# A change to a kernel

A Trainium2 kernel in raw Bass. Each change is traced through the code before it is run; then its result is given, and at the end why.

## The inputs

From the reference program:

~~~python
D_MODEL = 1024
BATCH = 1
SEQ = 512
DEPTH = 2
N_MIXERS = 2
EPS = 1e-6
NEG_INF = -1e30
HG_HEADS = 8
HG_DK = 128
HG_DV = D_MODEL // HG_HEADS
HG_CHUNK = 64
NSA_HEADS = 16
NSA_KV = 4
NSA_GROUP = NSA_HEADS // NSA_KV
NSA_HD = D_MODEL // NSA_HEADS
CMP_LEN = 32
CMP_STRIDE = 16
SEL_LEN = 64
SEL_TOPK = 16
WINDOW = 512
Q_BLOCK = 32
FORCED_SCORE = 1e4
D_FF = 2816
CONV_W = 3
DEPTH_2 = 1
D_MIX = D_MODEL
ATT_WIDTH = D_MIX // 2
POOL_WIDTH = D_MIX - ATT_WIDTH
HEAD_DIM = 64
N_HEADS = ATT_WIDTH // HEAD_DIM
IDX_HEADS = 4
IDX_DIM = 64
IDX_ROPE_DIM = 32
INDEX_TOPK = 256
POOL_WINDOWS = (2, 4, 8, 16)
N_POOL_GROUPS = len(POOL_WINDOWS)
POOL_CH = POOL_WIDTH // N_POOL_GROUPS
ROPE_THETA = 10000.0
NORM_EPS = 1e-6
Q_BLOCK_2 = 128
IN_SPLITS = (ATT_WIDTH, ATT_WIDTH, ATT_WIDTH, IDX_HEADS * IDX_DIM, IDX_DIM, IDX_HEADS, POOL_WIDTH)
IN_COLS = sum(IN_SPLITS)
_drawn_inputs = setup_inputs
def setup_inputs(seed=0):
    out = dict(first_inputs(seed))
    for name, value in second_inputs(seed + 1).items():
        if name != "x":
            out[name + "_2"] = value
    return out
def setup_inputs(seed=0):
    import zlib
    import numpy as np
    out = dict(_drawn_inputs(seed))
    spreads = {}
    factors = {'norm_mix': 4.153,
     'norm_ffn': 4.608,
     'hg_gnorm': 6.855,
     'nsa_cmp_pe': 4.018,
     'ffn_conv_b': 6.146,
     'ffn1_norm_2': 4.722,
     'mix_norm_2': 4.058,
     'q_norm_2': 8.0,
     'k_norm_2': 8.0,
     'ffn2_norm_2': 7.487,
     'pool_scale_2': 2.713}
    for name, (base, spread) in spreads.items():
        noise = np.random.default_rng([zlib.crc32(name.encode()), seed]).standard_normal(out[name].shape)
        drawn = base * np.exp(spread * noise) if base else spread * noise
        out[name] = __import__('jax').numpy.asarray(drawn.astype(out[name].dtype))
    for name, factor in factors.items():
        out[name] = (out[name] * factor).astype(out[name].dtype)
    return out
~~~

## The kernel

This version passes the check below. Parts that the changes do not touch are left out, as marked.

~~~python
import numpy as np
import concourse.bass as bass
import concourse.mybir as mybir
F32 = mybir.dt.float32
F32R = mybir.dt.float32r
I32 = mybir.dt.int32
ALU = mybir.AluOpType
ACT = mybir.ActivationFunctionType
AX = mybir.AxisListType
P = 128
S = 512
D = 1024
# ... lines 13 to 24 left out
def constants():
    p = np.arange(P)[:, None]
    cols, at = [], {}
    def put(name, a):
        a = np.asarray(a, np.float32).reshape(P, -1)
        at[name] = (sum(c.shape[1] for c in cols), a.shape[1])
        cols.append(a)
# ... lines 32 to 53 left out
    return np.concatenate(cols, 1), at
# ... lines 55 to 58 left out
    def up(self, key, by=1):
        self.n += by
        assert (self.name, key) not in self.found, (self.name, key)
        self.found[self.name, key] = self.n
        return self.sem, by
# ... lines 64 to 67 left out
    def at(self, key):
        if not self.table:
            return self.sem, 1
        return self.sem, self.table[self.name, key]
class Lane:
    def __init__(self, e):
        self.e, self.passed = e, {}
    def wait_ge(self, sem, value):
        if self.passed.get(sem.name, 0) < value:
            self.e.wait_ge(sem, value)
            self.passed[sem.name] = value
SIGNALS = """
unit_multiplied vec_turned x_turned x_squares_summed mod_summed feature_sum
hg_scores hg_turned hg_states_in hg_out head_sum
dsa_scores dsa_turned dsa_out heads_turned
nsa_scores nsa_turned nsa_pair nsa_out pe_turned c_hidden c_value c_scores_by_key c_scores c_turned gates_turned index_heads index_scores pool_mixed out_turned
nsa_exp nsa_kept_act c_gate c_key_high c_kept c_exp c_probs
# ... lines 85 to 91 stand in the diff
squares_added
nsa_bias nsa_scaled key_twice c_zero c_bias c_less c_scaled
w_low_pool dsa_scaled
hg_key hg_total gated_g rotated_q rotated_k pool_step
silu hid_high
mod_rows mod_rows_kept squares_by_vector final_step hid_scaled pool_mean
first_copied up_part pool_sum feature_made
""".split()
class Kernel:
    def __init__(self, nc, io, const_at, table):
        self.nc, self.io, self.const_at = nc, io, const_at
        self.found = {}
        sem = lambda name: Signal(nc, name, table, self.found)
# ... lines 105 to 118 left out
    def sb(self, name, shape, dt=F32, at=None):
        size = int(np.prod(shape[1:])) * 4
        if at is None:
            at = self.free
            self.free += (size + LINE - 1) // LINE * LINE
        assert at + size <= self.nc.sbuf_usable_end, (name, at + size)
        return self.nc.alloc_sbuf_tensor_at(name, shape, dt, offset=at)
    def memory(self):
        nc, sb = self.nc, self.sb
# ... lines 128 to 132 left out
        self.h_at = self.free
# ... lines 134 to 144 left out
        self.ps = nc.alloc_psum_tensor("ps", [P, 8, S], F32)
        self.eps, self.lb, self.oml = self.small[:, 0:1], self.small[:, 8:16], self.small[:, 16:24]
        self.mod_rows = sb("mod_rows", [P, 1024], at=self.h_at)
# ... lines 148 to 154 left out
        at = ar + 81920 + 5 * 512
# ... lines 156 to 161 left out
        self.hid_lo = sb("hid_lo", [P, KF, S], F32R, at=ar + KF * 2048)
        self.cb = [sb(f"cb{j}", [P, S], at=ar + (2 * KF + j) * 2048) for j in range(2)]
        self.nq = sb("nsa_q", [P, 16, S], F32R, at=ar)
        self.nk = sb("nsa_k", [P, 8, S], F32R, at=ar + 32768)
        self.nk_lo = sb("nsa_k_lo", [P, 8, S], F32R, at=self.m_at + 12288)
        self.nc_kv = sb("nsa_ckv", [P, 2, 5, S], at=ar + 49152)
        self.nv = sb("nsa_v", [P, TT, S], at=ar + 69632)
        self.gate = sb("nsa_gate", [P, TT, 48], at=ar + 77824)
        self.w1 = sb("nsa_w1", [P, 2, 16, 64], at=ar + 78848)
        self.w2 = self.small[:, 64:128]
        self.pe_rows = self.small[0:64, 192:256]
        at = [self.m_at]
        def tmp(name, shape, dt=F32):
            t = sb(name, shape, dt, at=at[0])
# ... lines 176 to 183 stand in the diff
        assert at[0] <= self.m_at + 12288
        self.gT = self.c_sT[0:48, :]
        self.n_pT = [sb(f"nsa_pT{j}", [P, 1280], at=ar + 49152 + j * 5120) for j in range(2)]
        self.n_p = [sb(f"nsa_p{j}", [P, 1280], at=ar + (59392, 64512, 78848)[j]) for j in range(3)]
        self.spc = sb("c_p", [P, S], at=ar + 83968)
        st = sb("nsa_stat", [P, 256], at=ar + 86016)
        self.n_mx, self.n_rs, self.n_rec = (st[:, 16 * j:16 * j + 12].rearrange("p (a t) -> p a t", a=3) for j in range(3))
        self.cm, self.rc, self.fc = (st[:, 64 + 16 * j:80 + 16 * j] for j in range(3))
        self.n_b = [sb(f"nsa_b{j}", [P, S], at=ar + 87040 + j * 2048) for j in range(2)]
        self.c_pT = sb("c_pT", [P, S], at=ar + 94208)
        self.tq, self.tk, self.tv = (sb(f"dsa_{n}", [P, TT, S], at=ar + j * 8192) for j, n in enumerate("qkv"))
        self.relu = [sb(f"relu{j}", [P, S], at=ar + j * 2048) for j in range(4)]
        self.d_p = [sb(f"dsa_p{j}", [P, 1280], at=ar + j * 5120) for j in range(3)]
        self.ti = sb("dsa_i", [P, TT, 324], at=ar + 24576)
# ... lines 198 to 214 left out
        self.out_tok = sb("out_tok", [P, TT, D], at=self.h_at)
# ... lines 216 to 253 left out
        io, at, used = self.io, {}, [0] * 4
# ... lines 255 to 270 left out
    def plan(self):
        io, self.unit = self.io, {}
# ... lines 273 to 283 left out
        def unit(width, fast=None, slots=SPL):
# ... lines 285 to 297 left out
        def k_tiles(w, cols):
            return lambda u: [(kk, slice(0, cols.stop - cols.start), w[(2 * u + kk) * P:(2 * u + kk + 1) * P, cols])
                              for kk in range(2)]
        def both(gate_w, up_w, f0):
            cols = slice(f0 * P, f0 * P + 256)
            return lambda u: [(slice(0, 2), slice(half * 256, half * 256 + 256),
                               w[2 * u * P:(2 * u + 2) * P, cols].rearrange("(kk p) c -> p kk c", p=P))
# ... lines 305 to 422 left out
def raw_free(K, e, key, before):
    if type(key) is tuple and key[1] == PLAIN_GROUPS:
        e.wait_ge(*K["unit_multiplied"].at(K.unit[key[0], 0] - 1))
# ... lines 426 to 433 left out
def sync_program(K):
    nc, sp = K.nc, K.sp
    def weights(n):
        key, slot, pieces = K.loads[n]
        raw_free(K, sp, key, K.raw_before[n])
        for kk, cols, src in pieces:
            two = K.w_raw[slot][:, :].rearrange("p (kk c) -> p kk c", kk=4 if type(key) is tuple else 2)
            nc.sync.dma_start(two[:, kk, cols], src).then_inc(*K.raw_landed[slot].more(key))
# ... lines 442 to 463 left out
    for half in halves_of("ffn_d"):
        for t in range(TT):
            cols = slice(half * 512, half * 512 + 512)
            sp.wait_ge(*K["out_copied"].at((t, half)))
            nc.sync.dma_start(out[:, t:t + 1, cols], K.out_tok[:, t:t + 1, cols]).then_inc(*K.out_stored.more("all"))
# ... lines 469 to 484 left out
    tensor_norm_rest(K, "nsa", 5)
# ... lines 486 to 521 left out
        ins = K.nc.tensor.matmul(K.ps[:, bank, n:n + 1], K.m_acc[:, slot, n * P:(n + 1) * P], K.ones[:, 0:1], start=True, stop=True)
# ... lines 523 to 533 left out
        ins = K.nc.tensor.transpose(K.ps[:, bank + n // 4, n % 4 * P:(n % 4 + 1) * P], K.mod_rows[:, n * P:(n + 1) * P], K.ident)
# ... lines 535 to 550 left out
        bank, total = (4 if tag == "ffn_c" else 0) + n, K.plain_sum[s]
        K.pe.wait_ge(*K["squares_by_vector"].at((s, 7)))
        K.pe.wait_ge(*K["x_new"].at((tag, norm_order(tag)[5])))
        ins = K.nc.tensor.matmul(K.ps[:, bank, :], K.ones, total[:, :], start=True, stop=True)
# ... lines 555 to 558 left out
def tensor_unit_products(K, tag, u, items, done=None, midway=None):
    n = 0
    for at, (out, lhsT, rhs, start, stop) in enumerate(items):
        if midway and 2 * at == len(items):
            midway()
        ins = K.nc.tensor.matmul(out, lhsT, rhs, start=start, stop=stop)
        last = at == len(items) - 1
        if last:
            ins.then_inc(*K["unit_multiplied"].up(u))
# ... lines 568 to 574 left out
def feature_items(K, u, banks, moving=None, count=KD, by_bank=False, first=0):
# ... lines 576 to 584 left out
def token_items(K, u, banks, width, by_bank=False, features=None, count=KD):
# ... lines 586 to 595 left out
def hid_items(K, u, n, banks, by_token, by_bank=False):
# ... lines 597 to 610 left out
def tensor_first_unit(K, h_tag, u0, banks, width=None):
# ... lines 612 to 629 left out
    ins.then_inc(*K["unit_multiplied"].up(u0))
def tensor_group(K, h_tag, u0, banks, width=None, beside=None, tag=None, midway=None, first=False):
# ... lines 632 to 640 left out
        at = (u0 + u, pairs[u])
# ... lines 642 to 668 left out
def summed_beside(K, e, n, gi, j):
    e.wait_ge(*(K["feature_sum"].at((("hg_in", n, gi), j)) if j < 3 else K["unit_multiplied"].at(K.unit["hg", n, gi] + 3)))
def tensor_hgrn_beside(K, i):
    pe, (n, gi, u) = K.pe, beside_levels(i)
    at, banks, before = K.unit["hg", n, gi] + u, range(4, 8), beside_levels(i - 1) if i else ("q", 1, 3)
# ... lines 674 to 678 left out
        ins = K.nc.tensor.matmul(out, lhsT, rhs, start=start, stop=stop)
        if u == 3 and index % 6 == 5 and index < 23:
            ins.then_inc(*K["feature_sum"].up((("hg_in", n, gi), index // 6)))
    ins.then_inc(*K["unit_multiplied"].up(at))
# ... lines 683 to 690 left out
def tensor_hgrn_mix(K):
# ... lines 692 to 744 left out
    def output(h):
# ... lines 746 to 752 left out
        else:
            pe.wait_ge(*K["squared"].at(("head", h - 2)))
# ... lines 755 to 761 left out
    def square_sum(h):
        pe.wait_ge(*K["squared"].at(("head", h)))
# ... lines 764 to 782 left out
        for after, fn in ((2, turn), (3, carry), (5, square_sum), (4, output)):
# ... lines 784 to 794 left out
    tile, at = K.decay_at[m] if m else (K.proj[:, 8:16, :].rearrange("p h t -> p (h t)"), 0)
# ... lines 796 to 811 left out
    at = K.unit[tag + "_out", gi] + u
# ... lines 813 to 820 left out
    before = PLAIN_BEFORE.get(tag)
# ... lines 822 to 838 left out
        tensor_group(K, tag, K.unit[tag, g], up_banks(tag, g), beside=beside if before and g == 0 else None,
                     first=g == 0 and not before)
# ... lines 841 to 881 left out
        before = PLAIN_BEFORE[tag]
# ... lines 883 to 888 left out
    before = {"ffn_a": "hg", "ffn_b": "nsa"}[tag]
# ... lines 890 to 899 left out
def tensor_fast_up(K, tag, emptied):
    pe, ps = K.pe, K.ps
    for g, product in fast_order():
        u, (_, feature, role) = K.unit[tag, g, product], PRODUCTS[product]
        bank, opens = fast_bank(tag, g, role), product in OPENING
# ... lines 905 to 923 left out
        ins.then_inc(*K["unit_multiplied"].up(u))
# ... lines 925 to 935 left out
def tensor_nsa_in(K):
# ... lines 937 to 942 left out
    def hidden(u):
        if u == 0:
            nsa_evac(K, pe, 0)
            nsa_evac(K, pe, 3)
            pe.wait_ge(*K["c_zero"].at(0))
            pe.wait_ge(*K["pe_kept"].at(0))
# ... lines 949 to 954 left out
    for gi in range(5):
# ... lines 956 to 960 left out
        else:
            nsa_evac(K, pe, gi - 2)
            if gi == 3:
                pe.wait_ge(*K["pe_kept"].at(0))
# ... lines 965 to 976 left out
ROW_AT = {3: 0, 2: 512, 0: 896, 1: 1024}
# ... lines 978 to 981 left out
def own_rows(head):
    return slice(64 * (head % 2), 64 * (head % 2) + 64)
# ... lines 984 to 989 left out
def tensor_nsa_mix(K):
    nc, pe = K.nc, K.pe
    def scores(u, slot):
        i, head, br = unit_of(u)
        if u:
            pe.wait_ge(*K["nsa_max"].at((u - 1, SLOTS[slot][-1])))
        for t in SLOTS[slot]:
            w, tok = (t + 1) * P, slice(t * P, (t + 1) * P)
            out = K.ps[:, score_bank(t), IN_SLOT[t]:IN_SLOT[t] + w]
            nc.tensor.matmul(out, K.nq[:, head, tok], K.nk[:, i + 4 * br, 0:w], start=True, stop=False)
            nc.tensor.matmul(out, K.nq[:, head, tok], K.nk_lo[:, i + 4 * br, 0:w], start=False, stop=True) \
# ... lines 1001 to 1010 left out
    def kept(u, bank):
        pe.wait_ge(*K["nsa_kept_vec" if bank == 5 else "nsa_kept_act"].at((u, bank)))
# ... lines 1013 to 1025 left out
    def compressed_values(p):
        i, j = p // 2, p % 2 * 2
        pe.wait_ge(*K["c_probs"].at(i))
        pe.wait_ge(*K["c_value_kept"].at(3))
        nc.tensor.matmul(K.ps[:, OUT_BANK, :], K.vbd[:, i, j:j + 2, :], K.c_pT[:, :], start=False, stop=True) \
            .then_inc(*K["nsa_pair"].up(p))
    def turn_gates():
        pe.wait_ge(*K["gates_kept"].at(0))
        for t in range(TT):
            ins = nc.tensor.transpose(K.ps[:, 5, t * 48:(t + 1) * 48], K.gT[:, t * P:(t + 1) * P], K.ident[0:48, 0:48])
        ins.then_inc(*K["gates_turned"].up(0))
    def compressed_keys():
        hs = K.c_hs
        pe.wait_ge(*K["c_hidden_out"].at(0))
        pe.wait_ge(*K["c_zero_vec"].at(0))
        for rows in (slice(0, 64), slice(64, P)):
            ins = nc.tensor.matmul(K.ps[rows, 6, 0:128], K.w2[0:64, :], hs[0:64, :, :], start=True, stop=True)
        for j in range(4):
            for gr in range(4):
                ins = nc.tensor.matmul(K.ps[32 * j:32 * j + 31, 6, 128 + gr * 64:192 + gr * 64], hs[64:P, gr, 0:31],
                                       K.w2[64:P, :], start=True, stop=True)
# ... lines 1047 to 1059 stand in the diff
            for t in range(TT):
                ins = nc.tensor.transpose(K.ps[:, 7, t * P:(t + 1) * P], K.c_sT[:, t * P:(t + 1) * P], K.ident)
            ins.then_inc(*K["c_scores"].up(i))
        elif step == 5:
            pe.wait_ge(*K["c_scaled"].at(i))
            for t in range(TT):
                ins = nc.tensor.transpose(K.ps[:, 7, t * P:(t + 1) * P], K.spc[:, t * P:(t + 1) * P], K.ident)
            ins.then_inc(*K["c_turned"].up(i))
    nsa_evac(K, pe, 2)
    nsa_evac(K, pe, 4)
    pe.wait_ge(*K["key_twice"].at((3, 1, 1)))
    for n in range(UNITS + 3):
        v = (n - 4) // 2 if n % 2 == 0 and n >= 4 else None
        if n < UNITS:
# ... lines 1074 to 1081 left out
            tensor_out_unit(K, "nsa", 0, 0)
        if n == 0:
            compressed_keys()
# ... lines 1085 to 1088 left out
        if n == 2:
            tensor_stay_busy(K, 1, 4)
            pe.wait_ge(*K["c_exp"].at("gates"))
            pe.wait_ge(*K["c_value_kept"].at(3))
# ... lines 1093 to 1100 left out
        if n == UNITS + 1:
            pe.wait_ge(*K["nsa_kept_act"].at((UNITS - 1, 6)))
            pe.wait_ge(*K["nsa_kept_vec"].at((UNITS - 1, 5)))
            pe.wait_ge(*K["c_probs"].at(3))
    for u in range(1, 4):
        tensor_out_unit(K, "nsa", 0, u)
    K.pe.wait_ge(*K["h_low"].at(("nsa_out", KD - 1)))
    for u in range(4):
        tensor_out_unit(K, "nsa", 1, u)
def dsa_evac(K, e, gi, n):
    e.wait_ge(*K["act_evac"].at(("dsa", gi, n)))
def tensor_dsa_in(K):
    nc, pe = K.nc, K.pe
    def index_heads():
        for n, (cols, rows) in enumerate(((slice(0, P), P), (slice(P, 2 * P), P), (slice(2 * P, 2 * P + 64), 64))):
            dsa_evac(K, pe, INDEX, n)
            pe.wait_ge(*K["rotated_v"].at("i"))
            for t in range(TT):
                ins = nc.tensor.transpose(K.ps[0:rows, n, t * P:(t + 1) * P], K.ti[:, t, cols], K.ident)
# ... lines 1120 to 1254 left out
        ins = K.nc.tensor.transpose(K.ps[:, n, j * P:(j + 1) * P], K.xT[:, half * 4 + j, t * P:(t + 1) * P], K.ident)
# ... lines 1256 to 1275 left out
def scalar_split(K, u):
# ... lines 1277 to 1280 left out
    if fast is not None and fast[2] in ADDED:
        act.wait_ge(*K["pool_sum"].at((*fast[:2], PRODUCTS[fast[2]][0])))
    elif fast is not None and fast[2] in WEIGHTS_IN:
# ... lines 1284 to 1286 left out
    if K.slot_before[u] is not None:
        act.wait_ge(*K["unit_multiplied"].at(K.slot_before[u]))
    K.nc.scalar.activation(K.half(K.hi(u), width), K.half(K.raw(u), width), ACT.Copy) \
        .then_inc(*K["w_high"].up(u))
def scalar_start(K):
# ... lines 1292 to 1299 left out
    for kt in range(KD):
        act.wait_ge(*K["x_turned"].at(kt))
        nc.scalar.activation(K.xT[:, kt, :], K.ps[:, kt % 4, :], ACT.Copy).then_inc(*K["x_in"].up(kt))
# ... lines 1303 to 1329 left out
def scalar_norm_apply(K, tag, h_tag, bias, need=None):
# ... lines 1331 to 1336 left out
        K.nc.scalar.activation(hi, t, ACT.Identity, bias=bias(kt)).then_inc(*K["h_high"].up((h_tag, kt)))
# ... lines 1338 to 1341 left out
def scalar_norm(K, tag, h_tag, bias, need=None):
    scalar_rstd(K, tag)
    scalar_norm_apply(K, tag, h_tag, bias, need)
def plain_tile_free(K, e, tag, kt):
    if tag == "dsa":
        e.wait_ge(*K["unit_multiplied"].at(K.unit["dsa_out", HALVES[1]] + OUT_PAIRS["dsa"].index(kt // 2)))
def scalar_plain_high(K, tag, n):
# ... lines 1349 to 1351 left out
    K.nc.scalar.activation(K.h_hi[:, kt, :], K.xT[:, kt, :], ACT.Copy, scale=K.plain_gain[tag][:, kt:kt + 1]) \
# ... lines 1353 to 1365 left out
    r, bank = (K.rstd_first if second else K.rstd_of[tag])[:, :], 4 if tag == "ffn_c" else 0
    scalar_ln_exp(K)
    act.wait_ge(*K["x_squares_summed"].at((s, "all")))
    ins = nc.scalar.activation(r, K.ps[:, bank, :], ACT.Ln, bias=K.eps, scale=1.0 / D)
    if tag == "ffn_c":
        ins = nc.scalar.activation(K.token_rstd, K.ps[:, bank + 1, 0:TT], ACT.Ln, bias=K.eps, scale=1.0 / D)
    ins.then_inc(*K["rstd"].up((tag, "ln")))
    act.wait_ge(*K["rstd"].at((tag, "ln")))
    ins = nc.scalar.activation(r, r, ACT.Exp, scale=-0.5)
    if tag == "ffn_c":
        ins = nc.scalar.activation(K.token_rstd, K.token_rstd, ACT.Exp, scale=-0.5)
# ... lines 1377 to 1383 left out
def scalar_hgrn_in(K):
    nc, act = K.nc, K.act
    F, GT = KD, 3 * KD
    for i, n in enumerate("fq"):
        for gi in range(2):
# ... lines 1389 to 1393 left out
            act.wait_ge(*K["unit_multiplied"].at(u0 + 3))
            for j in range(4):
# ... lines 1396 to 1400 left out
                elif j % 2 == 0:
                    ins = nc.scalar.activation(K.proj[:, kt, :], src, ACT.Copy)
# ... lines 1403 to 1406 left out
    for u in range(4):
        if u == 3:
            for j in (0, 2):
                summed_beside(K, act, "q", 1, j)
                nc.scalar.activation(K.proj[:, 4 + j, :], K.ps[:, 4 + j, :], ACT.Copy).then_inc(*K["act_evac"].up(("hg", "q", 4 + j)))
# ... lines 1412 to 1414 left out
def scalar_hgrn_mix(K):
    nc, act = K.nc, K.act
    def place(m, h):
# ... lines 1418 to 1420 left out
        for r in range(0, P, 2 * hs):
            rows, cols = slice(r, r + hs), slice(r + hs, r + 2 * hs)
            ins = nc.scalar.activation(chunks(K.hg_scT[:, h, :])[rows, :, cols], chunks(K.ps[:, level_bank(m, h), :])[rows, :, cols], ACT.Copy)
        ins.then_inc(*K["hg_placed_act"].up(n))
    def keep_turned(h):
# ... lines 1426 to 1428 left out
        nc.scalar.activation(K.hg_kdT[h % 2][:, :], K.ps[:, 4 + h % 2, :], ACT.Copy).then_inc(*K["hg_turned_kept"].up(h))
    def square(h):
        act.wait_ge(*K["hg_out"].at(h))
        nc.scalar.activation(hgrn_tiles(K, h)[2], K.ps[:, 2 + h % 2, :], ACT.Square).then_inc(*K["squared"].up(("head", h)))
# ... lines 1433 to 1439 left out
    def high(h):
        act.wait_ge(*K["gated_g"].at(h))
        nc.scalar.activation(K.h_hi[:, h, :], hgrn_tiles(K, h)[0], ACT.Copy).then_inc(*K["h_high"].up(("hg_out", h)))
    def evac(n, gi, j):
# ... lines 1444 to 1447 left out
        else:
            ins = nc.scalar.activation(K.hg_v[:, j, gi * 512:gi * 512 + 512], src, ACT.Copy)
# ... lines 1450 to 1468 left out
        for after, fn in ((2, keep_turned), (5, rstd), (4, square), (6, high)):
# ... lines 1470 to 1503 left out
    K.nc.scalar.add_instruction(mybir.InstLoadActFuncSet(name=K.nc.get_next_instruction_name(), act_func_set_id=LN_EXP, ins=[], outs=[]))
def scalar_mod_rows(K, layer, bank):
    K.act.wait_ge(*K["mod_rows"].at(layer))
    K.nc.scalar.activation(K.mod_rows[:, :], K.ps[:, bank:bank + 2, :].rearrange("p b c -> p (b c)"), ACT.Copy) \
        .then_inc(*K["mod_rows_kept"].up(layer))
def scalar_features(K, tag, u):
    before = PLAIN_BEFORE.get(tag)
    if before and 2 <= u < 4:
        for kt in range(4 * (u - 2), 4 * (u - 2) + 4):
            K.act.wait_ge(*K["x_new"].at((before, kt)))
            K.nc.scalar.activation(K.features_raw[:, kt, :], K.xT[:, kt, :], ACT.Copy, scale=K.plain_gain[before][:, kt:kt + 1]) \
                .then_inc(*K["h_high"].up((tag, "raw", kt)))
    if u >= 4:
        name = ("t1", "t3", "t2", "t4")[u - 4]
        K.act.wait_ge(*K["feature_made"].at((tag, name)))
        K.nc.scalar.activation(K.feat[name][:, :, 0, :], K.feat_raw[name][:, :, 1, :], ACT.Copy).then_inc(*K["h_high"].up((tag, name)))
def scalar_fast_up(K, tag, conv):
# ... lines 1521 to 1536 left out
    for n, (g, product) in enumerate(order):
        if 0 < n < len(order) + SPL - 3:
            scalar_split(K, first + n + 3)
        if product == "p1":
            act.wait_ge(*K["unit_multiplied"].at(first + n))
            if g > PLAIN_GROUPS:
                act.wait_ge(*K["up_part"].at((tag, g - 1, "gate1")))
            nc.scalar.activation(K.u2[:, :, :], first_sum(g), ACT.Copy).then_inc(*K["first_copied"].up((tag, g)))
            if conv is not None and g > PLAIN_GROUPS:
                gate(g - 1)
        elif product == "p2" and conv is not None:
            act.wait_ge(*K["unit_multiplied"].at(first + n))
            if g > PLAIN_GROUPS:
                act.wait_ge(*K["hid_conv"].at((tag, g - 1, 1, 2)))
            nc.scalar.activation(K.gate_raw[:, :, early], first_sum(g), ACT.Copy).then_inc(*K["act_evac"].up((tag, "gate", g)))
# ... lines 1552 to 1560 left out
def scalar_hid_high(K, tag, n):
    pair, act = n % UP_GROUPS, K.act
    if n < 2:
        act.wait_ge(*K["unit_multiplied"].at(K.unit[tag, UP_GROUPS - 1, ("p5", "p7")[n]]))
    else:
        act.wait_ge(*K["unit_multiplied"].at(K.unit[tag, "down"] + n - 2))
    act.wait_ge(*K["hid_gated"].at((tag, pair, 1) if pair < PLAIN_GROUPS else (tag, pair)))
    K.nc.scalar.activation(K.ring_hi[n % 2][:, :, :], K.hid[:, 2 * pair:2 * pair + 2, :], ACT.Copy).then_inc(*K["hid_high"].up((tag, n)))
def scalar_ffn(K, tag, conv=False):
    nc, act = K.nc, K.act
    for g in range(PLAIN_GROUPS if tag in FAST else UP_GROUPS):
# ... lines 1572 to 1580 left out
        act.wait_ge(*K["unit_multiplied"].at(u0 + 3))
# ... lines 1582 to 1586 left out
        for j in range(0 if tag in FAST else 2):
            act.wait_ge(*K["hid_gated"].at((tag, g, j)))
            nc.scalar.activation(K.hid_hi[:, 2 * g + j, :], K.cb[j][:, :], ACT.Copy).then_inc(*K["hid_high"].up((tag, g, j)))
# ... lines 1590 to 1615 left out
def scalar_x_by_token(K, t, half):
    if t == 0:
        K.act.wait_ge(*K["unit_multiplied"].at(K.unit["ffn_d", "down"] - 1))
    K.act.wait_ge(*K["x_by_token"].at(t))
    K.nc.scalar.activation(K.out_tok[:, t, half * 512:(half + 1) * 512], K.ps[:, 4 + t, :], ACT.Copy).then_inc(*K["x_by_token_kept"].up(t))
def scalar_nsa_in(K):
    nc, act = K.nc, K.act
    def evac(gi, n):
        b = 4 * (gi % 2) + n
        act.wait_ge(*K["unit_multiplied"].at(K.unit["nsa", gi] + 3))
        if gi == 0:
            for half in range(2):
                ins = nc.scalar.activation(K.nc_kv[0:64, n // 2, n % 2 * 2 + half, :], K.ps[64 * half:64 * half + 64, b, :], ACT.Copy)
            ins.then_inc(*K["act_evac"].up(("nsa", gi, n)))
        elif gi < 3:
            for half in range(2):
                own, head = own_rows(half), 2 * (n + 4 * (gi - 1)) + half
                nc.scalar.activation(K.nq[own, head, :], K.ps[own, b, :], ACT.Copy, scale=0.125).then_inc(*K["query_high"].up(("nsa", head)))
        elif gi == 3:
            for half in range(2):
                own = own_rows(half)
                ins = nc.scalar.activation(K.nk[own, 2 * n + half, :], K.ps[own, b, :], ACT.Copy)
            ins.then_inc(*K["act_evac"].up(("nsa", gi, n)))
        elif n % 2 == 0:
            nc.scalar.activation(K.nv[:, n, :], K.ps[:, b, :], ACT.Copy).then_inc(*K["act_evac"].up(("nsa", gi, n)))
# ... lines 1641 to 1649 left out
    act.wait_ge(*K["c_hidden_bias"].at(0))
    nc.scalar.activation(K.c_sig[:, :, 0:31], K.ps[:, 7, 0:124].rearrange("p (a b) -> p a b", a=4), ACT.Sigmoid,
                         bias=K.c_bias[:, 0:1]).then_inc(*K["c_gate"].up(0))
def scalar_nsa_mix(K):
    nc, act = K.nc, K.act
    def weights(u, t):
        at, w = ROW_AT[t], (t + 1) * P
        sc, j = K.n_p[u % 3][:, at:at + w], u % 3
        act.wait_ge(*K["nsa_max"].at((u, t)))
        nc.scalar.activation(sc, sc, ACT.Exp, bias=K.n_mx[:, j, t:t + 1], scale=-1.0, accum_out=K.n_rs[:, j, t:t + 1]) \
            .then_inc(*K["nsa_exp"].up((u, t)))
    def keep_turned(u, bank):
        at, w = {4: (0, 512), 6: (1024, 256)}[bank]
# ... lines 1663 to 1665 left out
        nc.scalar.activation(K.n_pT[u % 2][:, at:at + w], K.ps[:, bank, 0:w], ACT.Copy).then_inc(*K["nsa_kept_act"].up((u, bank)))
    def high(p):
        act.wait_ge(*K["nsa_pair"].at(p))
        nc.scalar.activation(K.h_hi[:, p, :], K.ps[:, OUT_BANK, :], ACT.Copy).then_inc(*K["h_high"].up(("nsa_out", p)))
# ... lines 1670 to 1673 left out
    def compressed(i, step):
        if step == 0:
# ... lines 1676 to 1678 left out
            nc.scalar.activation(K.c_sT[:, :], K.ps[:, 7, :], ACT.Copy).then_inc(*K["c_kept"].up(i))
# ... lines 1680 to 1682 left out
        elif step == 5:
# ... lines 1684 to 1686 left out
            nc.scalar.activation(K.c_pT[:, :], K.ps[:, 7, :], ACT.Copy).then_inc(*K["c_probs"].up(i))
# ... lines 1688 to 1690 left out
    for n in range(UNITS + 4):
        if n >= 7 and n % 4 == 3:
            high((n - 7) // 4)
        if n % 2 and 0 <= n - 3 < UNITS:
            keep(n - 3)
        if n == 0:
            gates()
        if n < UNITS:
            for t in (3, 2):
                weights(n, t)
        if n % 2 and 0 <= n - 2 < UNITS:
            keep(n - 2)
        if 1 <= n < UNITS and (n - 1) % 8 == 5:
            compressed((n - 1) // 8, 5)
        if n < UNITS:
            for t in (0, 1):
# ... lines 1707 to 1714 stand in the diff
def scalar_dsa_in(K):
    nc, act = K.nc, K.act
    def index_heads():
        act.wait_ge(*K["rotated_v"].at("i"))
        for n in range(2):
            act.wait_ge(*K["index_heads"].at(n))
            nc.scalar.activation(K.iT[:, n, :], K.ps[:, n, :], ACT.Copy).then_inc(*K["index_kept"].up(n))
        act.wait_ge(*K["index_heads"].at(2))
        nc.scalar.activation(K.iT[0:64, 2, :], K.ps[0:64, 2, :], ACT.Copy)
        nc.scalar.activation(K.iT[64:P, 2, :], K.ps[0:64, 2, :], ACT.Copy).then_inc(*K["index_kept"].up(2))
    def index_scores(t):
        w = (t + 1) * P
        for h in range(4):
# ... lines 1728 to 1742 left out
    def heads_high(name, dst, base, scale):
        for p in range(4):
            act.wait_ge(*K["heads_turned"].at((name, p)))
            nc.scalar.activation(dst[:, p, :], K.ps[:, base + p, :], ACT.Copy, scale=scale).then_inc(*K["heads_high"].up((name, p)))
    def evac(gi, n):
# ... lines 1748 to 1750 left out
        else:
            act.wait_ge(*K["unit_multiplied"].at(K.unit["dsa", gi] + 3))
# ... lines 1753 to 1756 left out
        nc.scalar.activation(dst[:, n, :], K.ps[:, 4 * (gi % 2) + n, 0:width], ACT.Copy,
# ... lines 1758 to 1788 left out
def scalar_dsa_mix(K):
    nc, act = K.nc, K.act
    def weights(u, t):
        at, w = ROW_AT[t], (t + 1) * P
# ... lines 1793 to 1796 left out
    def keep_turned(u, bank):
        at, w = {4: (0, 512), 6: (1024, 256)}[bank]
# ... lines 1799 to 1801 left out
        nc.scalar.activation(K.d_pT[u % 2][:, at:at + w], K.ps[:, bank, 0:w], ACT.Copy).then_inc(*K["dsa_kept_act"].up((u, bank)))
    def high(v):
        act.wait_ge(*K["dsa_out"].at(v))
        nc.scalar.activation(K.h_hi[:, v, :], K.ps[:, OUT_BANK, :], ACT.Copy).then_inc(*K["h_high"].up(("dsa_out", v)))
    def pool_mean(n):
        d = K.pool_buf[n % 2][:, n, :]
        act.wait_ge(*K["pool_corrected"].at(n))
        nc.scalar.activation(d, d, ACT.Copy, scale=1.0 / (2 << n)).then_inc(*K["pool_mean"].up(n))
    def pooled_high(n):
        act.wait_ge(*K["pool_mixed"].at(n))
        nc.scalar.activation(K.h_hi[:, 4 + n, :], K.ps[:, 4 + n, :], ACT.Copy, scale=K.v["pool_scale"][:, n:n + 1]) \
# ... lines 1813 to 1853 left out
def vector_split(K, u):
# ... lines 1855 to 1860 left out
    K.nc.vector.tensor_tensor(K.half(K.lo(u), width), K.half(K.raw(u), width), hi, ALU.subtract) \
# ... lines 1862 to 1867 left out
        ins = K.nc.vector.tensor_scalar(acc, raw, c, None, ALU.mult)
    else:
        dve.wait_ge(*K["mod_unit_added"].at((layer, part, kt - 1)))
        ins = K.nc.vector.scalar_tensor_tensor(acc, raw, c, acc, ALU.mult, ALU.add)
# ... lines 1872 to 1887 left out
def vector_start(K):
# ... lines 1889 to 1901 left out
    nc.vector.tensor_tensor(e0, l0, mx, ALU.subtract)
    nc.vector.tensor_tensor(e1, l1, mx, ALU.subtract).then_inc(*K["small_vec"].up("lb_less"))
# ... lines 1904 to 1930 left out
def vector_norm_apply(K, tag, h_tag, scale, bias, need=None):
# ... lines 1932 to 1936 left out
    def low(kt):
        t, hi, lo = nt[kt % 4][:, :], K.h_hi[:, kt, :].bitcast(F32), K.h_lo[:, kt, :]
        dve.wait_ge(*K["h_high"].at((h_tag, kt)))
        nc.vector.scalar_tensor_tensor(lo, t, bias(kt), hi, ALU.add, ALU.subtract).then_inc(*K["h_low"].up((h_tag, kt)))
# ... lines 1941 to 1948 left out
def vector_plain_low(K, tag, n):
    kt = norm_order(tag)[n]
    K.dve.wait_ge(*K["h_high"].at((PLAIN[tag], kt)))
    K.nc.vector.scalar_tensor_tensor(K.h_lo[:, kt, :], K.xT[:, kt, :], K.plain_gain[tag][:, kt:kt + 1], K.h_hi[:, kt, :].bitcast(F32),
                                     ALU.mult, ALU.subtract).then_inc(*K["h_low"].up((PLAIN[tag], kt)))
# ... lines 1954 to 1988 left out
def vector_hgrn_in(K):
    nc, dve = K.nc, K.dve
    F, m = KD, 0
    for i, n in enumerate("fq"):
        for gi in range(2):
# ... lines 1994 to 2000 left out
            dve.wait_ge(*K["unit_multiplied"].at(u0 + 3))
# ... lines 2002 to 2031 left out
def vector_hgrn_mix(K):
# ... lines 2033 to 2036 left out
        n, (_, _, _, scT, ps) = level_number(-1, 2 * p + 1), hgrn_pair(K, p)
# ... lines 2038 to 2041 left out
        n, hs, (_, _, _, scT, ps) = level_number(m, 2 * p + 1), 1 << m, hgrn_pair(K, p)
# ... lines 2043 to 2109 left out
    def low(h):
        dve.wait_ge(*K["h_high"].at(("hg_out", h)))
        dve.wait_ge(*K["hg_out"].at(h))
        nc.vector.tensor_tensor(K.h_lo[:, h, :], hgrn_tiles(K, h)[0], K.h_hi[:, h, :].bitcast(F32), ALU.subtract) \
# ... lines 2114 to 2148 left out
        for after, fn in ((3, states), (5, normed), (6, low)):
            if 0 <= i - after < KD:
                fn(i - after)
def vector_add_to_x(K, tag, kt, gain):
# ... lines 2153 to 2157 left out
    K.dve.wait_ge(*(K["unit_multiplied"].at(last) if kt % 4 == 3 else K["feature_sum"].at(((tag, kt // 4), kt % 4))))
# ... lines 2159 to 2172 left out
def vector_out_proj(K, tag, gain, beside=None):
# ... lines 2174 to 2202 left out
def vector_features(K, tag, u):
# ... lines 2204 to 2208 left out
    def made(name, a, b):
        nc.vector.tensor_tensor(K.feat_raw[name][:, :, 1, :], a, b, ALU.subtract).then_inc(*K["feature_made"].up((tag, name)))
# ... lines 2211 to 2225 left out
def vector_feature_low(K, tag, name):
    K.dve.wait_ge(*K["h_high"].at((tag, name)))
    K.nc.vector.tensor_tensor(K.feat[name][:, :, 1, :], K.feat_raw[name][:, :, 1, :], K.feat[name][:, :, 0, :].bitcast(F32), ALU.subtract) \
        .then_inc(*K["h_low"].up((tag, name)))
def vector_fast_up(K, tag, conv):
    nc, dve, first, before = K.nc, K.dve, K.unit[tag, PLAIN_GROUPS, "p5"], PLAIN_BEFORE.get(tag)
# ... lines 2232 to 2252 left out
    for n, (g, product) in enumerate(order):
# ... lines 2254 to 2263 left out
        dve.wait_ge(*K["unit_multiplied"].at(first + n))
        if product == "p6":
            dve.wait_ge(*K["first_copied"].at((tag, g)))
            nc.vector.tensor_tensor(u2, bank(g, "W"), u2, ALU.subtract).then_inc(*made(g, "u2"))
# ... lines 2268 to 2270 left out
            nc.vector.tensor_tensor(two(g)[:, :, late], two(g)[:, :, late], bank(g, "Y"), ALU.subtract).then_inc(*made(g, "up1"))
# ... lines 2272 to 2276 left out
        elif product == "p3":
            late_gate = gate_buf if conv is None else gate_raw
            nc.vector.tensor_tensor(late_gate[:, :, late], bank(g, "Y"), u2, ALU.subtract).then_inc(*made(g, "gate1"))
# ... lines 2280 to 2292 left out
def vector_hid_low(K, tag, n):
    pair, ring = n % UP_GROUPS, n % 2
    K.dve.wait_ge(*K["hid_high"].at((tag, n)))
    K.nc.vector.tensor_tensor(K.ring_lo[ring][:, :, :], K.hid[:, 2 * pair:2 * pair + 2, :], K.ring_hi[ring][:, :, :].bitcast(F32), ALU.subtract) \
        .then_inc(*K["hid_low"].up((tag, n)))
def vector_ffn(K, tag, gain, conv=None):
    nc, dve, cb = K.nc, K.dve, [K.cb_of(tag, j) for j in range(2)]
    before = PLAIN_BEFORE.get(tag)
    if conv is not None:
        wt, bias = K.v[f"conv_w{conv}"].rearrange("p (w k) -> p w k", w=3), K.v[f"conv_b{conv}"]
    for g in range(PLAIN_GROUPS if tag in FAST else UP_GROUPS):
# ... lines 2304 to 2315 left out
        dve.wait_ge(*K["unit_multiplied"].at(u0 + 3))
# ... lines 2317 to 2348 left out
        for j in range(0 if tag in FAST else 2):
            hi = K.hid_hi[:, 2 * g + j, :]
            dve.wait_ge(*K["hid_high"].at((tag, g, j)))
            nc.vector.tensor_tensor(K.hid_lo[:, 2 * g + j, :], cb[j], hi.bitcast(F32), ALU.subtract) \
# ... lines 2353 to 2384 left out
def vector_nsa_in(K):
    nc, dve = K.nc, K.dve
    def clear():
        dve.wait_ge(*K["mod_summed"].at((1, 4)))
        nc.vector.memset(K.c_hs[:, :, :], 0.0)
        nc.vector.memset(K.vbd[:, :, :, :], 0.0).then_inc(*K["c_zero_vec"].up(0))
    def keep_positions():
        pe = K.ps[0:64, 4, 0:64].rearrange("p (a l) -> p a l", a=2)
        dve.wait_ge(*K["pe_turned"].at(0))
        dve.wait_ge(*K["c_zero"].at(0))
        nc.vector.tensor_copy(K.nc_kv[0:64, :, 4, 0:32], pe)
        nc.vector.tensor_copy(K.nc_kv[64:P, :, 4, 0:31], pe[:, :, 1:32]).then_inc(*K["pe_kept"].up(0))
    def evac(gi, n):
        b = 4 * (gi % 2) + n
        dve.wait_ge(*K["unit_multiplied"].at(K.unit["nsa", gi] + 3))
# ... lines 2400 to 2404 left out
        elif gi < 3:
            for half in range(2):
                own, other, head = own_rows(half), own_rows(half + 1), 2 * (n + 4 * (gi - 1)) + half
                dve.wait_ge(*K["query_high"].at(("nsa", head)))
                ins = nc.vector.scalar_tensor_tensor(K.nq[other, head, :], K.ps[own, b, :], 0.125, K.nq[own, head, :].bitcast(F32),
                                                     ALU.mult, ALU.subtract)
            ins.then_inc(*K["dve_evac"].up(("nsa", gi, n)))
        elif gi == 3:
            dve.wait_ge(*K["act_evac"].at(("nsa", 3, n)))
            for half in range(2):
                own = own_rows(half)
                ins = nc.vector.tensor_tensor(K.nk_lo[own, 2 * n + half, :], K.ps[own, b, :], K.nk[own, 2 * n + half, :].bitcast(F32),
                                              ALU.subtract)
# ... lines 2418 to 2434 left out
    nc.vector.tensor_copy(K.c_bias[:, 0:1], K.ps[:, 7, 124:125]).then_inc(*K["c_hidden_bias"].up(0))
    dve.wait_ge(*K["unit_multiplied"].at(K.unit["nsa", 5] + 3))
    nc.vector.tensor_copy(K.gT[:, :], K.ps[0:48, 4, :]).then_inc(*K["gates_kept"].up(0))
    dve.wait_ge(*K["c_hidden_bias"].at(0))
    dve.wait_ge(*K["c_gate"].at(0))
    nc.vector.scalar_tensor_tensor(K.c_hs[:, :, 0:31], K.ps[:, 7, 0:124].rearrange("p (a b) -> p a b", a=4), K.c_bias[:, 0:1],
                                   K.c_sig[:, :, 0:31], ALU.add, ALU.mult).then_inc(*K["c_hidden_out"].up(0))
def vector_nsa_mix(K):
    nc, dve = K.nc, K.dve
    s3 = K.spc[:, :].rearrange("p (r n) -> p r n", n=32)
    def scores(u, t):
        at, w, head = ROW_AT[t], (t + 1) * P, unit_of(u)[1]
        dve.wait_ge(*K["nsa_scores"].at((u, SLOTS[SLOT_OF[t]][-1])))
        dve.wait_ge(*K["nsa_bias"].at(head))
        if u >= 3:
            dve.wait_ge(*K["nsa_turned"].at((u - 3, 6)))
        nc.vector.tensor_tensor_reduce(K.n_p[u % 3][:, at:at + w], K.ps[:, score_bank(t), IN_SLOT[t]:IN_SLOT[t] + w],
                                       K.n_b[head % 2][:, (3 - t) * P:S], -1.0, 3e38, ALU.add, ALU.min, K.n_mx[:, u % 3, t:t + 1]).then_inc(*K["nsa_max"].up((u, t)))
    def reciprocal(u):
        dve.wait_ge(*K["nsa_exp"].at((u, 1)))
        nc.vector.reciprocal(K.n_rec[:, u % 3, :], K.n_rs[:, u % 3, :]).then_inc(*K["nsa_rec"].up(u))
    def keep_turned(u):
        dve.wait_ge(*K["nsa_turned"].at((u, 5)))
        if u >= 2:
            dve.wait_ge(*K["nsa_out"].at((u - 2) // 2))
        nc.vector.tensor_copy(K.n_pT[u % 2][:, 512:1024], K.ps[:, 5, :]).then_inc(*K["nsa_kept_vec"].up((u, 5)))
    def low(p):
# ... lines 2462 to 2471 stand in the diff
        dve.wait_ge(*K["c_zero_vec"].at(0))
        nc.vector.tensor_copy(K.vbd[rows, :, j, :], K.ps[rows, 6, 128:384].rearrange("p (g d) -> p g d", g=4)) \
            .then_inc(*K["c_value_kept"].up(j))
    def compressed(i, step):
        if step == 1:
            dve.wait_ge(*K["c_scores"].at(i))
            dve.wait_ge(*K["c_bias"].at((i, 3)))
            if i:
                dve.wait_ge(*K["c_turned"].at(i - 1))
            nc.vector.tensor_tensor(K.spc[:, :], K.ps[:, 7, :], K.self_bc[:, :], ALU.add).then_inc(*K["c_add"].up(i))
            dve.wait_ge(*K["c_add"].at(i))
            nc.vector.tensor_reduce(K.cm, s3, AX.X, ALU.max).then_inc(*K["c_max"].up(i))
        elif step == 3:
            dve.wait_ge(*K["c_exp"].at(i))
            nc.vector.tensor_reduce(K.rc, s3, AX.X, ALU.add).then_inc(*K["c_fac"].up((i, 0)))
            dve.wait_ge(*K["c_fac"].at((i, 0)))
            nc.vector.reciprocal(K.rc, K.rc).then_inc(*K["c_fac"].up((i, 1)))
            dve.wait_ge(*K["c_fac"].at((i, 1)))
            nc.vector.tensor_tensor(K.rc, K.rc, K.c2["seen"], ALU.mult).then_inc(*K["c_fac"].up((i, 2)))
            dve.wait_ge(*K["c_fac"].at((i, 2)))
            gt = K.gate[:, :, 12 * i:12 * i + 12].rearrange("p t (j b) -> p t j b", b=3)
            nc.vector.tensor_tensor(K.fc.rearrange("p (t j) -> p t j", t=TT), K.rc.rearrange("p (t j) -> p t j", t=TT), gt[:, :, :, 0],
                                    ALU.mult).then_inc(*K["c_fac"].up((i, 3)))
    for n in range(UNITS + 4):
        if n >= 7 and n % 4 == 3:
            low((n - 7) // 4)
        if 0 <= n - 3 < UNITS:
            keep_turned(n - 3)
        if n < UNITS:
            scores(n, 3)
        if 1 <= n <= UNITS:
            reciprocal(n - 1)
# ... lines 2504 to 2511 stand in the diff
                compressed_value(j)
        if 1 <= n < UNITS:
            compressed((n - 1) // 8, (n - 1) % 8)
def rotate_vector(K, x, heads, half, tables):
    nc, dve = K.nc, K.dve
    x1, x2 = x[:, :, :, 0:half], x[:, :, :, half:2 * half]
    t = [b[:, 0:TT * heads * half].rearrange("p (t h d) -> p t h d", t=TT, h=heads) for b in K.rt]
    c1, s2, c2, s1 = (tb.rearrange("p (t d) -> p t d", t=TT).unsqueeze(2).broadcast_to([P, TT, heads, half]) for tb in tables)
    nc.vector.tensor_tensor(t[0], x1, c1, ALU.mult)
    nc.vector.tensor_tensor(t[1], x2, s2, ALU.mult)
    nc.vector.tensor_tensor(t[2], x2, c2, ALU.mult)
    nc.vector.tensor_tensor(t[3], x1, s1, ALU.mult).then_inc(*K["rotated_v"].up("products"))
    dve.wait_ge(*K["rotated_v"].at("products"))
    nc.vector.tensor_tensor(x1, t[0], t[1], ALU.subtract)
    nc.vector.tensor_tensor(x2, t[2], t[3], ALU.add).then_inc(*K["rotated_v"].up("i"))
def vector_dsa_in(K):
# ... lines 2528 to 2573 left out
    def heads_low(name, lo, hi, base, scale):
        for p in range(4):
            dve.wait_ge(*K["heads_high"].at((name, p)))
            nc.vector.scalar_tensor_tensor(lo[:, p, :], K.ps[:, base + p, :], scale, hi[:, p, :].bitcast(F32), ALU.mult, ALU.subtract) \
# ... lines 2578 to 2609 left out
    at, w = ROW_AT[t], (t + 1) * P
# ... lines 2611 to 2618 left out
def vector_dsa_mix(K):
# ... lines 2620 to 2624 left out
        at, w = {5: (512, 512), 6: (1024, 256)}[bank]
# ... lines 2626 to 2629 left out
    def low(v):
        dve.wait_ge(*K["h_high"].at(("dsa_out", v)))
        nc.vector.tensor_tensor(K.h_lo[:, v, :], K.ps[:, OUT_BANK, :], K.h_hi[:, v, :].bitcast(F32), ALU.subtract) \
            .then_inc(*K["h_low"].up(("dsa_out", v)))
    def pooled_low(n):
        dve.wait_ge(*K["h_high"].at(("dsa_out", 4 + n)))
        nc.vector.scalar_tensor_tensor(K.h_lo[:, 4 + n, :], K.ps[:, 4 + n, :], K.v["pool_scale"][:, n:n + 1],
                                       K.h_hi[:, 4 + n, :].bitcast(F32), ALU.mult, ALU.subtract).then_inc(*K["h_low"].up(("dsa_out", 4 + n)))
# ... lines 2638 to 2656 left out
def vector_add_by_token(K, t, half, gain):
    x = K.out_tok[:, t, half * 512:(half + 1) * 512]
    K.dve.wait_ge(*(K["unit_multiplied"].at(K.unit["ffn_d", "down"] + KF - 1) if t == TT - 1 else K["feature_sum"].at((("ffn_d", half), t))))
# ... lines 2660 to 2715 left out
        K.nc.gpsimd.dma_start(out, K.blocks[tag, g, block], accum_op=ALU.add).then_inc(*K.sum_landed[sum_signal(g, after)].up((tag, g, name), 16))
# ... lines 2717 to 2755 left out
def gpsimd_mod_load(K, m):
# ... lines 2757 to 2760 left out
        before = MOD_BESIDE[(m - ahead) // KD]
        K.pool.wait_ge(*K["mod_unit_added"].at((before[0], before[1], (m - ahead) % KD)))
    elif started:
        tag = "ffn_a" if m < MODS_A else "ffn_b"
        K.pool.wait_ge(*K["unit_multiplied"].at(K.unit[tag, "down"] - 1))
# ... lines 2766 to 2809 left out
def gpsimd_nsa(K):
# ... lines 2811 to 2813 left out
    def bias(head):
        if head >= 2:
            pool.wait_ge(*K["nsa_max"].at((head // 2 * 4 - 2 + head % 2, 1)))
        nc.gpsimd.tensor_scalar(K.n_b[head % 2][:, :], dist, slope[:, head:head + 1], None, ALU.mult).then_inc(*K["nsa_bias"].up(head))
    def compressed_bias(i):
        if i:
            pool.wait_ge(*K["c_add"].at(i - 1))
# ... lines 2821 to 2832 left out
    def scale(u):
        i, head, br = unit_of(u)
        if u == 0:
            pool.wait_ge(*K["key_twice"].at((3, 1, 1)))
        pool.wait_ge(*K["nsa_rec"].at(u))
        pool.wait_ge(*K["c_exp"].at("gates"))
        for t in (3, 2, 0, 1):
            p = K.n_p[u % 3][:, ROW_AT[t]:ROW_AT[t] + (t + 1) * P]
            g = 3 * head + 1 + br
            ins = nc.gpsimd.tensor_scalar(p, p, K.n_rec[:, u % 3, t:t + 1], K.gate[:, t, g:g + 1], ALU.mult, ALU.mult)
        ins.then_inc(*K["nsa_scaled"].up(u))
    def compressed(i, step):
        if step == 1:
            pool.wait_ge(*K["c_max"].at(i))
            nc.gpsimd.tensor_tensor(s3, s3, K.cm.unsqueeze(2).broadcast_to([P, 16, 32]), ALU.subtract).then_inc(*K["c_less"].up(i))
            if i < 3:
                compressed_bias(i + 1)
        elif step == 4:
            pool.wait_ge(*K["c_fac"].at((i, 3)))
            nc.gpsimd.tensor_tensor(s3, s3, K.fc.unsqueeze(2).broadcast_to([P, 16, 32]), ALU.mult).then_inc(*K["c_scaled"].up(i))
    pool.wait_ge(*K.phase_landed.at("nsa"))
    nc.gpsimd.memset(K.nc_kv[:, :, 4, :], 0.0).then_inc(*K["c_zero"].up(0))
    for head in range(2):
        bias(head)
    pool.wait_ge(*K["mod_summed"].at((1, 4)))
# ... lines 2858 to 2866 stand in the diff
        if n % 4 == 3 and n < UNITS - 1:
            bias((n + 1) // 2)
        elif n % 4 == 0 and n < UNITS:
            bias(n // 2 + 1)
        scale(n - 1)
        if n < UNITS and (n - 1) % 8 == 1:
            compressed((n - 1) // 8, 1)
def gpsimd_dsa(K):
    nc, pool = K.nc, K.pool
    def low(u):
        pool.wait_ge(*K["w_high"].at(u))
        hi = K.hi(u)[:, :].bitcast(F32)
        nc.gpsimd.tensor_tensor(K.lo(u)[:, :], K.raw(u)[:, :], hi, ALU.subtract).then_inc(*K["w_low_pool"].up(u))
    def rotate(name, x, n):
# ... lines 2881 to 2896 left out
        nc.gpsimd.tensor_tensor(x1, t[0], t[1], ALU.subtract)
# ... lines 2898 to 2929 left out
    for n in range(4):
        d, uu = K.pool_buf[n % 2][:, n, :], K.u[:, n, :]
        pool.wait_ge(*K["pool_mean"].at(n))
        nc.gpsimd.tensor_tensor(uu, d, uu, ALU.subtract).then_inc(*K["pooled"].up(n))
# ... lines 2934 to 2936 left out
    K = Kernel(nc, io, const_at, table)
# ... lines 2938 to 2962 left out
~~~

## The check

Each version is built for the chip and then run in the instruction-level simulator with its race detector on. The run must end, and the outputs must be finite and agree with the reference within bounds. A version can fail by a data race, a semaphore race, a deadlock, NaN or inf, wrong values, a read of memory that it has not written, or a refusal by the build. The simulator fills memory that was never written with NaN and refuses most reads of bytes that still belong to an earlier tile. The race detector takes semaphore waits and drains, with what follows from them, as order. Queue order serves between TensorE's matmuls and transposes, except in the row-tile case below; on another engine it does not order a compute instruction's write after an earlier compute instruction's read, whatever the distance. It also counts as data races, when nothing orders them, two engines on one PSUM bank and 32-partition quadrant, reads included; two matmuls from different row tiles of one tiling mode into one bank and quadrant; and two Pool instructions in which different Q7 cores both read or both write the same 16 partitions, the cores being counted from each operand's start partition. A wait on an engine's compute instruction covers its earlier compute instructions. Most reads of SBUF or PSUM bytes last written under another tensor's name are refused, padding included.

## Change 1, to the kernel above

~~~diff
--- before.py
+++ after.py
@@ -85,7 +85,7 @@
 w_high small_act x_in h_high squared rstd act_evac hg_placed_act hg_turned_kept
 head_rstd dsa_exp dsa_kept_act query_high heads_high index_kept relu
 w_low mod_unit_added mod_ready small_vec vec_copied x_new scaled h_low dve_evac hg_placed hg_query hg_state head_scaled
-nsa_max nsa_rec nsa_kept_vec pe_kept gates_kept c_hidden_bias c_hidden_out c_key_low c_value_kept c_zero_vec c_add c_max c_fac
+nsa_max nsa_rec nsa_kept_vec pe_kept gates_kept c_hidden_bias c_hidden_out c_value_kept c_zero_vec c_add c_max c_fac
 dsa_max dsa_rec dsa_kept_vec head_summed
 heads_low index_acc topk_max topk_out masked rotated_v tables_v pool_corrected pooled out_copied x_by_token x_by_token_kept
 hid_conv hid_gated hid_low
@@ -176,8 +176,7 @@
             at[0] += (int(np.prod(shape[1:])) * 4 + 31) // 32 * 32
             return t
         self.vbd = tmp("c_vbd", [P, 4, 4, 64])
-        self.kc = sb("c_kc", [P, 4, 224], F32R, at=self.h_at + 6 * 2048)
-        self.kc_lo = sb("c_kc_lo", [P, 4, 224], F32R, at=self.h_at + 16384 + 6 * 2048)
+        self.kc = sb("c_kc", [P, 4, 32], at=self.h_at + 6 * 2048)
         self.c_hs, self.c_sig = tmp("c_hs", [P, 4, 32]), tmp("c_sig", [P, 4, 32])
         self.c_sT, self.self_bc = tmp("c_sT", [P, S]), tmp("c_bias", [P, S])
         self.c_bias = tmp("c_hidden_bias", [P, 8])
@@ -1047,13 +1046,11 @@
         ins.then_inc(*K["c_value"].up(0))
     def compressed(i, step):
         if step == 0:
-            pe.wait_ge(*K["c_key_low"].at(0))
+            pe.wait_ge(*K["c_key_high"].at(0))
             if i:
                 pe.wait_ge(*K["c_probs"].at(i - 1))
             for j in range(4):
-                head, cols = 4 * i + j, slice(96 - 32 * j, 224 - 32 * j)
-                nc.tensor.matmul(K.ps[:, 7, :], K.kc[:, i, cols], K.nq[:, head, :], start=j == 0, stop=False)
-                ins = nc.tensor.matmul(K.ps[:, 7, :], K.kc_lo[:, i, cols], K.nq[:, head, :], start=False, stop=j == 3)
+                ins = nc.tensor.matmul(K.ps[32 * j:32 * j + 32, 7, :], K.kc[:, i, :], K.nq[:, 4 * i + j, :].bitcast(F32), start=True, stop=True)
             ins.then_inc(*K["c_scores_by_key"].up(i))
         elif step == 1:
             pe.wait_ge(*K["c_kept"].at(i))
@@ -1707,8 +1704,7 @@
                 weights(n, t)
         if n == 0:
             act.wait_ge(*K["c_value"].at(0))
-            act.wait_ge(*K["c_zero"].at("keys"))
-            nc.scalar.activation(K.kc[:, :, 96:128], K.ps[:, 6, 0:128].rearrange("p (a b) -> p a b", a=4), ACT.Copy) \
+            nc.scalar.activation(K.kc[:, :, :], K.ps[:, 6, 0:128].rearrange("p (a b) -> p a b", a=4), ACT.Copy) \
                 .then_inc(*K["c_key_high"].up(0))
         if 1 <= n < UNITS and (n - 1) % 8 != 5:
             compressed((n - 1) // 8, (n - 1) % 8)
@@ -2462,10 +2458,6 @@
         dve.wait_ge(*K["h_high"].at(("nsa_out", p)))
         nc.vector.tensor_tensor(K.h_lo[:, p, :], K.ps[:, OUT_BANK, :], K.h_hi[:, p, :].bitcast(F32), ALU.subtract) \
             .then_inc(*K["h_low"].up(("nsa_out", p)))
-    def compressed_keys():
-        kc_p = K.ps[:, 6, 0:128].rearrange("p (a b) -> p a b", a=4)
-        dve.wait_ge(*K["c_key_high"].at(0))
-        nc.vector.tensor_tensor(K.kc_lo[:, :, 96:128], kc_p, K.kc[:, :, 96:128].bitcast(F32), ALU.subtract).then_inc(*K["c_key_low"].up(0))
     def compressed_value(j):
         rows = slice(32 * j, 32 * j + 31)
         dve.wait_ge(*K["c_value"].at(0))
@@ -2504,8 +2496,6 @@
         if n < UNITS:
             for t in (2, 0, 1):
                 scores(n, t)
-        if n == 0:
-            compressed_keys()
         if n == 1:
             dve.wait_ge(*K["c_exp"].at("gates"))
             for j in range(4):
@@ -2858,9 +2848,6 @@
     compressed_bias(0)
     for n in range(4):
         both_halves(n)
-    pool.wait_ge(*K["unit_multiplied"].at(K.unit["nsa", 5] + 3))
-    nc.gpsimd.memset(K.kc[:, :, :].bitcast(F32), 0.0)
-    nc.gpsimd.memset(K.kc_lo[:, :, :].bitcast(F32), 0.0).then_inc(*K["c_zero"].up("keys"))
     for n in range(1, UNITS + 1):
         if 1 <= n < UNITS and (n - 1) % 8 == 4:
             compressed((n - 1) // 8, 4)
~~~

### Trace

1. The diff, hunk by hunk.
- Hunk 1: the signal `c_key_low` leaves the list.
- Hunk 2: `kc` shrinks from [P, 4, 224] F32R to [P, 4, 32] F32 at the same address `h_at + 6*2048`; `kc_lo` goes.
- Hunk 3: TensorE `compressed` step 0 waits on `c_key_high` instead of `c_key_low`; eight accumulating matmuls into all of bank 7 become four single fp32 matmuls, one per 32-partition quadrant of bank 7.
- Hunk 4: ScalarE drops the wait on `c_zero` "keys" and copies bank 6, columns 0:128, into the whole of `kc`.
- Hunks 5 and 6: VectorE's `compressed_keys` and its call at n == 0 go, with its wait on `c_key_high` and its increment of `c_key_low`.
- Hunk 7: GpSimd loses a wait on `unit_multiplied` ("nsa", 5)+3, two memsets and the increment `c_zero` "keys".

2. Arithmetic. The old window `cols = slice(96 - 32*j, 224 - 32*j)` put the keys (columns 96:128) at output partitions 0:32 for j = 0 (window 96:224), 32:64 for j = 1 (64:192), 96:128 for j = 3 (0:128). The new output `ps[32*j:32*j+32, 7, :]` is the same placement. lhsT is [128, 32], rhs [128, 512], output [32, 512] fp32, one bank. For i = 0 the heads are 0..3, for i = 3 they are 12..15, as before. `nq` holds the high part in `own` rows and the low part in `other` rows; bank 6 holds the keys in both halves (`for rows in (slice(0, 64), slice(64, P))`), so the 128-row contraction gives k·(q_hi + q_lo). The fp32 `kc` replaces kc + kc_lo. The sum matches the old one to rounding.

3. Legality and PSUM bits. Output start partitions are 0, 32, 64, 96; the Trainium skill, "TensorE: Matmul & The Clock Gate", allows these as column tile positions, set by the output's start partition. Both operands are F32 after `.bitcast(F32)`, and both start at partition 0, so all four matmuls use one row tile and differ only in column tile. Each has `start=True`, which clears bits only in its own quadrant, and nothing accumulates. The four together fill partitions 0:128, columns 0:512, which `c_sT` copies after `c_scores_by_key`, raised on the last matmul in TensorE queue order. The bitcast keeps the tensor name `nsa_q`. The operands are legal.

4. Is all of `kc` written before it is read? ScalarE writes `K.kc[:, :, :]`, 128 values per partition, under `c_kc`. Its source, `ps[rows, 6, 0:128]`, is fully written from `hs[0:64, :, :]`, cleared by `memset(K.c_hs...)` so column 31 is zero. TensorE reads only after `c_key_high` 0. The memsets are no longer needed for content.

5. Is the write of `kc` ordered after the previous readers of those bytes? The address lies in the `h` area, which the "nsa" input units read on TensorE. The removed Pool wait on unit ("nsa", 5)+3 served this. ScalarE still waits `c_value` 0, raised by the last matmul of `compressed_keys`, which TensorE issues in `tensor_nsa_mix` after those units; a wait covers the engine's earlier instructions. ScalarE's own earlier write of that tile and VectorE's read of it precede those units through `h_high` and `h_low`. Later, `high(6)` overwrites the bytes at n = 31 after `nsa_pair` 6, a TensorE increment after the last step 0 (i = 3, near n = 25). Both directions are held by those waits.

6. Semaphore counts. Values come from the table filled by `up`, keyed by name. `c_zero` keeps key 0, and the only printed waiter on "keys" is removed with it. `c_key_low` has no printed use left. `c_key_high` 0 is raised once at ScalarE n == 0, after `c_value` 0, which TensorE raises at its n == 0 before step 0. No cycle forms.

7. Pool order after hunk 7. Later Pool writes touch `n_b`, `n_p`, `spc`: `scale` waits `nsa_rec`, `compressed` waits `c_max` or `c_fac`, `bias` waits `nsa_max`. Each follows from `nsa_scores` or `c_scores`, TensorE increments issued after unit ("nsa", 5)+3. The dropped wait is implied there.

8. Bank 7 before step 0. The old wait on `c_key_low` covered VectorE's earlier work. Earlier readers of bank 7 are the `c_hidden_bias` copy, the `c_gate` sigmoid and the `c_hidden_out` product; TensorE waits `c_hidden_out` in `compressed_keys`, and that instruction itself waits `c_gate`. Bank 7 is free without the old wait.

9. What TensorE's `compressed_keys` writes to bank 6 has two readers: ScalarE's key copy (columns 0:128, all four quadrants, n == 0) and VectorE's `compressed_value(j)` (columns 128:384, quadrant j, n == 1). The Trainium skill, "PSUM — Partial Sum Buffer", counts two engines on one bank and quadrant as a collision, reads and disjoint columns included. The old order was VectorE's `dve.wait_ge(*K["c_key_high"].at(0))` in the removed function. Does another wait carry it?
- `compressed_value` waits `c_value` and `c_zero_vec`: neither follows the ScalarE copy.
- `c_exp` "gates": `gates()` runs at ScalarE n == 0 ahead of the weights and the copy, so it does not cover it (assuming the key is raised there; its body is left out).
- `reciprocal(0)` at n == 1 waits `nsa_exp` (0, 1). That is `weights(0, 1)`, issued in `for t in (0, 1)` immediately before `if n == 0:` with the copy. It covers earlier instructions only.
- `scores(1, t)` waits `nsa_scores` (1, ·) from TensorE. This carries the order only if TensorE passes its `c_key_high` wait before those scores. In the loop body `if n < UNITS:` opens each trip, and the other engines call `compressed((n-1)//8, (n-1)%8)`, placing step 0 of i = 0 at n = 1.

10. The TensorE loop lines 1074 to 1081, 1085 to 1088 and 1093 to 1100 are left out, so the place of `compressed(0, 0)` among the score slots is not printed. The printed lines give a bound: `scores(1, slot)` waits only `nsa_max` (0, ·), a VectorE signal independent of the copy, and ScalarE places `compressed` at the end of trip n = 1, after all four `weights(1, t)`. If TensorE issues one slot of scores(1) after step 0, VectorE's wait on that slot orders bank 6; otherwise nothing does. No printed line supplies that order.

11. TensorE's next write of bank 6 follows its own wait on `c_key_high` at step 0 and `c_value_kept` 3 at n == 2, so the write side is ordered.

12. Weighing. Values, initialisation, legality and semaphores close. One item stays open: the ScalarE read of bank 6 against VectorE's four reads at n == 1, whose direct ordering wait left with `compressed_keys`. Every printed VectorE wait falls short of the copy, `nsa_exp` (0, 1) by exactly one instruction; the remaining route needs an unprinted TensorE order. The forecast is a PSUM bank conflict on bank 6, reported as a data race.

Verdict before the run: it fails with a data race (chance of passing: 36 in 100).

### Result

The version failed with a data race.

~~~text
PsumBankConflict: PSUM bank conflict (core 0): DVE READ(ps) and the earlier Activation READ(ps) both use PSUM bank 6, partitions 0-31, and nothing orders them: the earlier instruction is Activation instruction #441 and engine DVE is only synchronized with Activation instructions through #440.
Prior Instruction I-16875 : ACT Activation wait:S[c_value]>=1 out=[dt.float32@c_kc_93_set:[[128, 128], [1, 128]]] in=[dt.float32@ps_set+3072:[[4096, 128], [1, 128]], 0, 1, 0] func=ActivationFunctionType.Copy  update:S[c_key_high]++1
Current Instruction I-20435 : DVE TensorCopy wait:S[c_zero_vec]>=1 out=[dt.float32@c_vbd_92_set:[[1024, 31], [256, 4], [1, 64]]] in=[dt.float32@ps_set+3200:[[4096, 31], [1, 256]]]  update:S[c_value_kept]++1
~~~

## Trying a fix

Step 9 found this fault. Activation #441 is the copy of bank 6 into `c_kc`, one instruction past `weights(0, 1)`, #440, up to which DVE is synchronized. The DVE TensorCopy into `c_vbd` on partitions 0-31 is `compressed_value(0)`. VectorE needs a wait on `c_key_high` before its first copy.

~~~diff
--- before.py
+++ after.py
@@ -2461,4 +2461,5 @@
     def compressed_value(j):
         rows = slice(32 * j, 32 * j + 31)
+        dve.wait_ge(*K["c_key_high"].at(0))
         dve.wait_ge(*K["c_value"].at(0))
         dve.wait_ge(*K["c_zero_vec"].at(0))
~~~

All four VectorE copies out of bank 6 now follow ScalarE's key copy, whose increment of `c_key_high` was already there, so no count changes. ScalarE reaches that copy after `weights(0, 1)`, which needs only `nsa_max` of unit 0, issued by VectorE at n == 0; no cycle forms. The remaining risk is a second race hidden by this one, in bank 7 or the bytes of `kc`, where steps 5 and 8 found the order held. Chance of passing: 85 in 100.

The patched version passed the check.

The run confirms that a VectorE wait on `c_key_high` closes the fault and that no second one was hidden behind it; the patched version was not run on a chip. The patch cures the fault and keeps the whole change. It gives up only the overlap of the two engines' reads of bank 6, which the rule forbids. That no cycle forms rested partly on the left-out body of `gates()`; the run bears it out.

## Why change 1 failed

The deciding rule is from the Trainium skill, "PSUM — Partial Sum Buffer": two engines on one bank and quadrant need an order, reads against reads included. Before the change, the wait on `c_key_high` in VectorE's `compressed_keys`, called at n == 0, gave it. A chip is exposed too if the reads overlap in time: that page reports `PSUM_COLLISION`, status 1004, and wrong read data for such a pair (not run for this kernel).

The trace in hindsight. The forecast was right, and step 9 decided it. Step 10 rested on left-out TensorE lines; the message settles that no TensorE route orders the key copy before `compressed_value(0)`. It settles too that the wait on `c_exp` "gates" does not cover that copy, as step 9 assumed. Step 7's list of later Pool writes is incomplete: `compressed_bias`, called from Pool's `compressed` step 1, prepares the bias `self_bc`, in a body partly left out. That call also stands behind the wait on `c_max`, so the conclusion holds. Steps 5, 6 and 11 leaned partly on left-out lines; the patched version keeps those places unchanged and passes the check.

To carry over. When a change deletes a function, list each wait it held and check which later instructions on that engine relied on it, especially reads of a PSUM bank and quadrant that another engine also reads, even at disjoint columns.
